# A change to a kernel

A Trainium2 kernel in Tile for eight cores. Each change is traced through the code before it is run; then its result is given, and at the end why.

## The inputs

From the reference program:

~~~python
D_MODEL = 1024
BATCH = 1
SEQ = 512
DEPTH = 1
HEAD_DIM = 64
A_HEADS = 8
A_KV_HEADS = 2
A_WINDOW = 128
B_HEADS = 8
B_KV_GROUPS = 2
CMP_BLOCK = 32
CMP_STRIDE = 16
CMP_HIDDEN = 256
SLC_BLOCK = 64
SLC_TOPK = 16
NSA_WINDOW = 512
NUM_BUCKETS = 32
MAX_DISTANCE = 128
D_FF = 2816
CONV_WIDTH = 3
Q_BLOCK = 128
EPS = 1e-6
NEG = -1e30
BIG = 1e30
A_Q_DIM = A_HEADS * HEAD_DIM
A_KV_DIM = A_KV_HEADS * HEAD_DIM
B_Q_DIM = B_HEADS * HEAD_DIM
B_KV_DIM = B_KV_GROUPS * HEAD_DIM
B_GATE_DIM = 3 * B_HEADS
IN_SPLITS = (A_Q_DIM, A_KV_DIM, A_KV_DIM, B_Q_DIM, B_KV_DIM, B_KV_DIM, B_KV_DIM, B_KV_DIM, B_KV_DIM, B_KV_DIM, B_GATE_DIM, D_MODEL, D_MODEL)
IN_DIM = sum(IN_SPLITS)
IN_OFFSETS = tuple(int(o) for o in np.cumsum(IN_SPLITS)[:-1])
kernel_name = 'hybrid_swa_nsa_convffn'
_drawn_inputs = setup_float32
def setup_float32(seed: int = 0) -> dict:
    key = jax.random.key(0)
    ks = jax.random.split(key, 20)
    f32 = jnp.float32
    def nrm(k, shape, scale):
        return jax.random.normal(k, shape, f32) * scale
    L, D = DEPTH, D_MODEL
    cmp_in = CMP_BLOCK * HEAD_DIM
    return {
        'x': nrm(ks[0], (BATCH, SEQ, D), 1.0),
        'norm_mix': 1.0 + nrm(ks[1], (L, D), 0.02),
        'w_in': nrm(ks[2], (L, D, IN_DIM), D ** -0.5),
        'attn_sinks': nrm(ks[3], (L, A_HEADS), 0.5),
        'cmp_pos_k': nrm(ks[4], (L, CMP_BLOCK, HEAD_DIM), 0.1),
        'cmp_w1_k': nrm(ks[5], (L, cmp_in, CMP_HIDDEN), cmp_in ** -0.5),
        'cmp_w2_k': nrm(ks[6], (L, CMP_HIDDEN, HEAD_DIM), CMP_HIDDEN ** -0.5),
        'cmp_pos_v': nrm(ks[7], (L, CMP_BLOCK, HEAD_DIM), 0.1),
        'cmp_w1_v': nrm(ks[8], (L, cmp_in, CMP_HIDDEN), cmp_in ** -0.5),
        'cmp_w2_v': nrm(ks[9], (L, CMP_HIDDEN, HEAD_DIM), CMP_HIDDEN ** -0.5),
        'w_up_a': nrm(ks[10], (L, A_Q_DIM, D), A_Q_DIM ** -0.5),
        'w_up_b': nrm(ks[11], (L, B_Q_DIM, D), B_Q_DIM ** -0.5),
        'w_out': nrm(ks[12], (L, D, D), D ** -0.5),
        'norm_ffn': 1.0 + nrm(ks[13], (L, D), 0.02),
        'w_ffn_in': nrm(ks[14], (L, D, 2 * D_FF), D ** -0.5),
        'conv_w': nrm(ks[15], (L, CONV_WIDTH, 2 * D_FF), CONV_WIDTH ** -0.5),
        'conv_b': nrm(ks[16], (L, 2 * D_FF), 0.01),
        'w_ffn_out': nrm(ks[17], (L, D_FF, D), D_FF ** -0.5),
        'rel_bias_table': nrm(ks[18], (NUM_BUCKETS, A_HEADS + B_HEADS), 0.5),
        'norm_final': 1.0 + nrm(ks[19], (D,), 0.02),
    }
def setup_float32(seed=0):
    import zlib
    import numpy as np
    out = dict(_drawn_inputs(seed))
    spreads = {}
    factors = {'norm_mix': 8.0,
     'attn_sinks': 51.86,
     'cmp_pos_k': 8.0,
     'cmp_pos_v': 10.525,
     'norm_ffn': 3.65,
     'conv_b': 7.658,
     'norm_final': 8.065}
    for name, (base, spread) in spreads.items():
        noise = np.random.default_rng([zlib.crc32(name.encode()), seed]).standard_normal(out[name].shape)
        drawn = base * np.exp(spread * noise) if base else spread * noise
        out[name] = __import__('jax').numpy.asarray(drawn.astype(out[name].dtype))
    for name, factor in factors.items():
        out[name] = (out[name] * factor).astype(out[name].dtype)
    return out
def setup_inputs():
    return {k: jnp.asarray(v).astype(jnp.bfloat16) for k, v in setup_float32(0).items()}
~~~

## The kernel

This version passes the check below. Parts that the changes do not touch are left out, as marked.

~~~python
import dataclasses
import math
import numpy as np
import ml_dtypes
from concourse import bass, mybir
AF = mybir.ActivationFunctionType
ALU = mybir.AluOpType
AX = mybir.AxisListType
BF = mybir.dt.bfloat16
F32 = mybir.dt.float32
HF = mybir.dt.float16
I32 = mybir.dt.int32
# ... lines 13 to 21 left out
def _constants():
    bf = ml_dtypes.bfloat16
    eye = np.eye(128, dtype=np.float32)
    anti = eye[::-1].copy()
    anti31 = np.zeros((128, 32), np.float32)
# ... lines 27 to 29 left out
    sel8 = (p[:, None] == p[None, :] % 8).astype(np.float32)
    cb = np.concatenate([eye, anti, anti31, sel8], axis=1).astype(bf)
    c64 = (p[:, None] % 64 == p[None, :] % 64).astype(np.float32) / 1024
    c8 = (p[:, None] // 8 == p[None, :] // 8).astype(np.float32) / 1024
    rows = (p >= 31).astype(np.float32)[:, None]
    cf = np.concatenate([c64, c8, rows], axis=1).astype(np.float32)
    oh = np.zeros((33, 2048), np.float32)
# ... lines 37 to 52 left out
        call = getattr(self._engine, name)
        def pinned(*args, **kwargs):
            return self._tc.keep_in_program_order(call(*args, **kwargs))
        return pinned
def kernel(tc, ins, outs):
    nc = tc.nc
    cb_np, cf_np, oh_np = _constants()
    cb_d = nc.inline_tensor(cb_np, "const_cb")
    cf_d = nc.inline_tensor(cf_np, "const_cf")
# ... lines 62 to 70 stand in the diff
    w_in = ins["w_in"][0].rearrange("(k p) n -> p k n", p=128)
    with (
        tc.sbuf_pool(name="c", bufs=1) as cp,
        tc.sbuf_pool(name="w", bufs=2) as wp,
        tc.sbuf_pool(name="w4", bufs=4) as wp4,
        tc.psum_pool(name="mm", bufs=4) as pmm,
        tc.psum_pool(name="pt", bufs=2) as ppt,
        tc.psum_pool(name="py", bufs=1) as ppy,
        tc.psum_pool(name="sm", bufs=1) as psm,
    ):
        every1 = cp.tile([128, 8, 512], HF, name="every1")
        gall = cp.tile([128, 8, 128], BF, name="gall")
        hidall = cp.tile([128, 8, 32], HF, name="hidall")
        yall = cp.tile([128, 8, 64], BF, name="yall")
        h2all = [cp.tile([128, 8, 8, 32], BF, name=f"h2all{h}") for h in range(2)]
        rsall = [cp.tile([128, 8, 128], BF, name=f"rsall{r}") for r in range(4)]
        ogall = [cp.tile([128, 8, 128], BF, name=f"ogall{r}") for r in range(4)]
        shared = [every1[:], gall[:], hidall[:], yall[:]] + [t[:] for t in h2all + rsall + ogall]
        zero = cp.tile([128, 512], BF, name="zero")
        DVE.memset(zero[:], 0.0)
# ... lines 91 to 135 stand in the diff
        gcol = cp.tile([128, 16], F32, name="gcol")
        identf = cp.tile([128, 128], F32, name="identf")
        ident16 = cp.tile([128, 128], HF, name="ident16")
        rbc = cp.tile([128, 512], F32, name="rbc")
        psr = psm.tile([128, 512], F32, name="sm")
        DVE.tensor_copy(identf[:], ident)
        DVE.tensor_copy(ident16[:], ident)
        def spread_rstd(t):
            PE.matmul(psr[:, 128 * t:128 * t + 128], lhsT=rstd[:, t:t + 1].to_broadcast([128, 128]), rhs=identf[:], start=True, stop=True)
        def gcols(o):
            ps = ppt.tile([128, 1024], BF, name="pst")
            PE.transpose(ps[:, 0:8], par[:, o // 8, :], ident[0:8, 0:8])
            DVE.tensor_copy(gcol[:, o:o + 8], ps[:, 0:8])
        for t in range(4):
            junk = wp.tile([128, 1024], BF, name="junk")
            ACT.activation(junk[:], xt[t][:], AF.Square, accum_out=ssq[:, t:t + 1])
            POOL.tensor_scalar(rstd[:, t:t + 1], ssq[:, t:t + 1], 1.0 / 1024, EPS, ALU.mult, ALU.add)
            POOL.tensor_tensor(rstd[:, t:t + 1], rstd[:, t:t + 1], half[:], ALU.pow)
            ps = ppt.tile([128, 1024], BF, name="pst")
            for k in range(8):
                PE.transpose(ps[:, 128 * k:128 * k + 128], xt[t][:, 128 * k:128 * k + 128], ident)
            DVE.tensor_copy(hT[:, :, 128 * t:128 * t + 128], ps[:].rearrange("p (k t) -> p k t", k=8))
            if t == 1:
                gcols(0)
# ... lines 160 to 167 stand in the diff
            for k in range(8):
                PE.matmul(psk[:], lhsT=wkvg[:, k, :], rhs=hT[:, k, :], start=k == 0, stop=k == 7)
                if k in (1, 3):
                    spread_rstd(2 + k // 2)
            ACT.copy(rbc[:], psr[:])
            mykv = cp.tile([128, 512], HF, name="mykv")
# ... lines 174 to 202 stand in the diff
            wfi = cp.tile([128, 8, 704], BF, name="wfi")
            wfo = cp.tile([128, 3, 1024], BF, name="wfo")
            cf = cp.tile([128, 257], F32, name="cf")
            c64, c8, rowmask = cf[:, 0:128], cf[:, 128:256], cf[:, 256:257]
            cw = cp.tile([4, 704], BF, name="cw")
            nf8 = cp.tile([8, 128], BF, name="nf8")
            xown = cp.tile([128, 512], BF, name="xown")
            wo = ins["w_out"][0].rearrange("(k p) n -> p k n", p=128)
            wf = ins["w_ffn_in"][0].rearrange("(k p) n -> p k n", p=128)
# ... lines 212 to 222 stand in the diff
            base = scr[:, :]
            def over(offset, ap):
                return bass.AP(tensor=base.tensor, offset=offset, ap=ap)
            SP.dma_start(out=biasA[:, 0:256], in_=over(640, [[1, 128], [1, 256]]))
            with nc.allow_non_contiguous_dma(reason="sink column"):
# ... lines 228 to 241 stand in the diff
            DVE.tensor_copy(posT[:], ps[:, 0:32])
            psh = [pmm.tile([128, 512], F32, name="ps") for _ in range(2)]
            hb = cp.tile([128, 1], F32, name="hb")
            for p in range(32):
                for i in range(2):
                    sl = slice(64 * i, 64 * i + 64)
                    PE.matmul(psh[i][sl, 32:33], lhsT=w1[sl, p, :], rhs=posT[sl, p:p + 1], start=p == 0, stop=p == 31)
# ... lines 249 to 288 stand in the diff
                n = 4 * len(slots)
                for i in range(n):
# ... lines 291 to 296 stand in the diff
            yps = ppy.tile([128, 512], F32, name="py")
            st = {}
            def stage_s(b, qt):
                q = slice(128 * qt, 128 * qt + 128)
                sps = pmm.tile([128, 512], F32, name="ps")
                if b == 0:
                    k0 = max(qt - 1, 0)
                    nb = qt + 1 - k0
                    n = 128 * nb + 1
                    PE.matmul(sps[:, n - 1:n], lhsT=anti, rhs=biasA[:, 256:257], start=True, stop=True)
                    PE.matmul(sps[:, 0:n - 1], lhsT=anti, rhs=biasA[:, 257 - n:256], start=True, stop=False)
                    rows, slot = slice(0, 64), 0
                else:
                    k0 = 0
                    nb = qt + 1
                    n = 128 * nb
                    PE.matmul(sps[:, 0:n], lhsT=anti, rhs=biasB[:, 512 - n:512], start=True, stop=False)
                    rows, slot = slice(64, 128), 1 + b
                PE.matmul(sps[:, 0:128 * nb], lhsT=qT[rows, q], rhs=kv[rows, slot, 128 * k0:128 * (k0 + nb)], start=False, stop=True)
                DVE.tensor_reduce(nmax[:, b, qt:qt + 1], sps[:, 0:n], axis=AX.X, op=ALU.max, negate=True)
                pr = wp4.tile([128, 512], HF, name="pr")
                ACT.activation(pr[:, 0:n], sps[:, 0:n], AF.Exp, bias=nmax[:, b, qt:qt + 1], accum_out=sums[:, b, qt:qt + 1])
                st[b, qt] = (k0, nb, pr)
            def scaled_ident(b, qt):
                dg = wp4.tile([128, 128], HF, name="dg")
                if b < 3:
                    DVE.reciprocal(rs[:, b, qt:qt + 1], sums[:, b, qt:qt + 1])
                if b == 0:
# ... lines 325 to 331 stand in the diff
                dg = st[b, qt, "d"]
                pst = ppt.tile([128, 512], F32, name="pst")
# ... lines 334 to 340 stand in the diff
                st[b, qt] = (k0, nb, prT)
            def stage_v(b, qt):
                k0, nb, prT = st[b, qt]
                o = yps[0:64, 128 * qt:128 * qt + 128] if b == 0 else yps[64:128, 128 * qt:128 * qt + 128]
                for i in range(nb):
                    PE.matmul(o, lhsT=V[:, 4 * b + k0 + i, :], rhs=prT[:, 128 * i:128 * i + 128],
                              start=i == 0 and (b == 0 or (b, qt) == (2, 0)), stop=i == nb - 1 and (b == 0 or (b, qt) == (1, 3)))
# ... lines 348 to 361 stand in the diff
            vc = cp.tile([32, 64], HF, name="vc")
            lcs = cp.tile([128, 4, 31], F32, name="lcs")
            pc = cp.tile([128, 4, 31], HF, name="pc")
# ... lines 365 to 371 stand in the diff
                psv = pmm.tile([128, 512], F32, name="ps")
                for jj in range(4):
                    PE.matmul(psv[0:31, 0:64], lhsT=hsel[64:128, jj, 0:31], rhs=w2[64:128, jj, :], start=jj == 0, stop=jj == 3)
                ACT.mul(vc[0:31, :], psv[0:31, 0:64], 0.5)
            def cmp_s():
                psx = pmm.tile([128, 512], F32, name="ps")
                for qt in range(4):
                    q = slice(128 * qt, 128 * qt + 128)
                    PE.matmul(psx[:, 32 * qt:32 * qt + 31], lhsT=biasC[:, q], rhs=anti31[0:31, 0:31], start=True, stop=False)
                    PE.matmul(psx[:, 32 * qt:32 * qt + 31], lhsT=qT[64:128, q], rhs=kc[64:128, 0:31], start=False, stop=True)
                lc = psx[:, 0:128].rearrange("p (t c) -> p t c", c=32)[:, :, 0:31]
                DVE.tensor_reduce(nmax[:, 3, :], lc, axis=AX.X, op=ALU.max, negate=True)
                DVE.tensor_tensor(lcs[:], lc, nmax[:, 3, :].unsqueeze(2).to_broadcast([128, 4, 31]), ALU.add)
                ACT.activation(pc[:], lcs[:], AF.Exp)
            def cmp_d():
                DVE.tensor_reduce(sums[:, 3, :], pc[:], axis=AX.X, op=ALU.add)
                DVE.reciprocal(rs[:, 3, :], sums[:, 3, :])
                for qt in range(4):
                    scaled_ident(3, qt)
            def cmp_t():
                pst = ppt.tile([128, 512], F32, name="pst")
                for qt in range(4):
                    PE.matmul(pst[0:31, 128 * qt:128 * qt + 128], lhsT=pc[:, qt, :], rhs=st[3, qt, "d"][:], start=True, stop=True)
                ACT.copy(pcT[0:31, :], pst[0:31, :])
# ... lines 396 to 413 stand in the diff
            cc.wait_inc(S[1], inc, acquire=[gall[:]])
            dummy2 = cp.tile([128, 1], F32, name="dummy2")
            def keep_warm(n):
                psw = psm.tile([128, 512], F32, name="sm")
                for _ in range(n):
                    PE.matmul(psw[:, 0:256], lhsT=zero[:, 0:128], rhs=zero[:, 0:256], start=True, stop=True)
            yT = cp.tile([128, 512], BF, name="yT")
            DVE.tensor_copy(yT[:, 0:256], yps[:, 0:256])
            ACT.copy(yT[:, 256:512], yps[:, 256:512])
            inc = cc.remote_dma_broadcast_einops(
                yall[:], yT[:], remote_sem=S[3], rearrange="R p (H S f) -> S p R (H f)", sizes={"f": 32, "H": 2})
            cc.wait_inc(S[3], inc, acquire=[yall[:]])
            hold(wout[0:1, 2, 0:1], yT[0:1, 0:1])
            SP.dma_start(out=wout[:, 2:5, :], in_=wo[:, 2:5, :])
            SP.dma_start(out=wout[:, 5:8, :], in_=wo[:, 5:8, :])
            SP.dma_start(out=wfi[:, :, 0:352], in_=wf[:, :, ds(352 * pid, 352)])
            SP.dma_start(out=wfi[:, :, 352:704], in_=wf[:, :, ds(2816 + 352 * pid, 352)])
            ACT.activation(dummy2[:], yT[:, 511:512], AF.Silu)
            ps = ppt.tile([128, 1024], BF, name="pst")
            cts = [(0, 128), (128, 128), (256, 96), (352, 128), (480, 128), (608, 96)]
            ccol = cp.tile([128, 6, 4], F32, name="ccol")
            DVE.memset(ccol[:], 0.0)
            for i, (o, n) in enumerate(cts):
                PE.transpose(ps[0:n, 4 * i:4 * i + 4], cw[:, o:o + n], ident[0:4, 0:4])
            for i0 in (0, 3):
                DVE.tensor_copy(ccol[:, i0:i0 + 2, :], ps[:, 4 * i0:4 * i0 + 8].rearrange("p (a b) -> p a b", b=4))
                DVE.tensor_copy(ccol[0:96, i0 + 2, :], ps[0:96, 4 * i0 + 8:4 * i0 + 12])
            psf = psm.tile([128, 512], F32, name="sm")
# ... lines 442 to 448 stand in the diff
            po = ppy.tile([128, 512], F32, name="py")
            for ch in range(2):
                cs = slice(4 * ch, 4 * ch + 4)
                pu = [pmm.tile([128, 512], F32, name="ps") for _ in range(2)]
                for c in range(4 * ch, 4 * ch + 4):
                    for r in range(8):
                        for a in range(2):
                            sl = slice(64 * a, 64 * a + 64)
                            PE.matmul(pu[a][:, 64 * (c % 4):64 * (c % 4) + 64], lhsT=wup[sl, r, 128 * c:128 * c + 128], rhs=yall[sl, r, :], start=r == 0, stop=r == 7)
                for a, m in ((0, ma), (1, mb)):
                    DVE.scalar_tensor_tensor(m[:, cs], gall[:, cs, 64 * a:64 * a + 64], 1.0, pu[a][:, 0:256].rearrange("p (c t) -> p c t", c=4), ALU.add, ALU.mult)
                DVE.tensor_tensor(mt[:, cs], ma[:, cs], mb[:, cs], ALU.add)
            for k in range(8):
                for hf in range(2):
                    PE.matmul(po[64 * hf:64 * hf + 64, :], lhsT=mt[:, k, :], rhs=wout[:, k, 512 * hf:512 * hf + 512], start=k == 0, stop=k == 7)
            x2 = cp.tile([128, 512], F32, name="x2")
            DVE.scalar_tensor_tensor(x2[:], po[:], 0.5, xown[:], ALU.mult, ALU.add)
            def row_rstd(src, cmat, name):
                junk = wp.tile([128, 1024], BF, name="junk")
# ... lines 468 to 474 stand in the diff
                s3 = cp.tile([128, 1], F32, name=name + "c")
                POOL.tensor_tensor(s3[:], s2[:], half[:], ALU.pow)
                return s3
            keep_warm(8)
            r2 = row_rstd(x2[:], c64, "n2")
            keep_warm(6)
            h2 = cp.tile([128, 512], BF, name="h2")
            DVE.tensor_scalar(h2[:], x2[:], r2[:], None, ALU.mult)
            pst = ppt.tile([128, 1024], BF, name="pst")
            for c in range(4):
                PE.transpose(pst[:, 128 * c:128 * c + 128], h2[:, 128 * c:128 * c + 128], ident)
            v = pst[:, 0:512].rearrange("p (c h H f) -> p h H c f", c=4, h=2, H=2)
            for H in range(2):
                h2s = cp.tile([128, 8, 32], BF, name=f"h2s{H}")
                for h in range(2):
                    DVE.tensor_tensor(h2s[:, 4 * h:4 * h + 4, :], v[:, h, H],
                                      gcol[:, 8 + 4 * h:12 + 4 * h].unsqueeze(2).to_broadcast([128, 4, 32]), ALU.mult)
                inc = cc.remote_dma_broadcast_einops(h2all[H][:], h2s[:], remote_sem=S[4 + H], repeat="R p k f -> S p R k f")
                cc.wait_inc(S[4 + H], inc, acquire=[h2all[H][:]])
            keep_warm(20)
            hold(wfo[0:1, 0, 0:1], h2s[0:1, 0, 0:1])
            SP.dma_start(out=wfo[:, 0:2, :], in_=wfod[0:256, :].rearrange("(c p) n -> p c n", p=128))
            SP.dma_start(out=wfo[0:96, 2, :], in_=wfod[256:352, :])
            for hf in range(2):
                SP.dma_start(out=xscr[:, 512 * hf:512 * hf + 512], in_=x2[64 * hf:64 * hf + 64, :])
            x2r = cp.tile([128, 4, 128], F32, name="x2r")
            xb = xscr[:, :]
            SP.dma_start(out=x2r[:], in_=bass.AP(tensor=xb.tensor, offset=0, ap=[[128, 128], [16384, 4], [1, 128]]))
# ... lines 503 to 570 stand in the diff
~~~

## The check

Each version is built for the chip and then run in the instruction-level simulator with its race detector on. The run must end, and the outputs must be finite and agree with the reference within bounds. A version can fail by a data race, a semaphore race, a deadlock, NaN or inf, wrong values, a read of memory that it has not written, or a refusal by the build. The simulator fills memory that was never written with NaN and refuses most reads of bytes that still belong to an earlier tile. Tile gives a tile its slot at its first write; tiles of one tag take their slots in the order in which the code first writes them, while other ready work may be reordered; a deadlock over slots is found when the kernel is built. The race detector takes semaphore waits and drains, with what follows from them, as order. Queue order serves between TensorE's matmuls and transposes, except in the row-tile case below; on another engine it does not order a compute instruction's write after an earlier compute instruction's read, whatever the distance. It also counts as data races, when nothing orders them, two engines on one PSUM bank and 32-partition quadrant, reads included; two matmuls from different row tiles of one tiling mode into one bank and quadrant; and two Pool instructions in which different Q7 cores both read or both write the same 16 partitions, the cores being counted from each operand's start partition. A wait on an engine's compute instruction covers its earlier compute instructions. Most reads of SBUF or PSUM bytes last written under another tensor's name are refused, padding included.

## Change 1, to the kernel above

~~~diff
--- before.py
+++ after.py
@@ -62,9 +62,6 @@
     oh_d = nc.inline_tensor(oh_np, "const_oh")
     scr = nc.dram_tensor("scr_bias", [2, 2048], BF)
     xscr = nc.dram_tensor("scr_x2", [64, 1024], F32)
-    pid = nc.partition_id()
-    g = pid // 4
-    j = pid % 4
     ds = bass.ds
     ACT, DVE, PE, SP, POOL = (_InOrder(tc, e) for e in (nc.scalar, nc.vector, nc.tensor, nc.sync, nc.gpsimd))
     x = ins["x"][0]
@@ -91,45 +88,45 @@
         psw = psm.tile([128, 512], F32, name="sm")
         for i in range(8):
             PE.matmul(psw[:], lhsT=zero[:, 0:128], rhs=zero[:], start=True, stop=True)
+        cb = cp.tile([128, 416], BF, name="cb")
+        SP.dma_start(out=cb[:, 0:128], in_=cb_d[:, 0:128])
+        ident, anti, anti31, sel8 = cb[:, 0:128], cb[:, 128:256], cb[:, 256:288], cb[:, 288:416]
+        xt = [cp.tile([128, 1024], BF, name=f"xt{t}") for t in range(4)]
+        for t in range(4):
+            SP.dma_start(out=xt[t][:], in_=x[128 * t:128 * t + 128, :])
+        par = cp.tile([8, 2, 128], BF, name="par")
+        ACT.dma_start(out=par[:, 0, :], in_=ins["norm_mix"][0].rearrange("(k p) -> k p", p=128))
         dummy = cp.tile([128, 2], F32, name="dummy")
         DVE.memset(dummy[:], 0.0)
         tab = cp.tile([33, 2], BF, name="tab")
         DVE.memset(tab[32:33, :], NEGV)
-        cb = cp.tile([128, 416], BF, name="cb")
-        SP.dma_start(out=cb[:, 0:128], in_=cb_d[:, 0:128])
-        ident, anti, anti31, sel8 = cb[:, 0:128], cb[:, 128:256], cb[:, 256:288], cb[:, 288:416]
-        xt = [cp.tile([128, 1024], BF, name=f"xt{t}") for t in range(4)]
-        par = cp.tile([8, 2, 128], BF, name="par")
-        ACT.dma_start(out=par[:, 0, :], in_=ins["norm_mix"][0].rearrange("(k p) -> k p", p=128))
-        for t in range(4):
-            (ACT if t == 2 else SP).dma_start(out=xt[t][:], in_=x[128 * t:128 * t + 128, :])
+        ACT.activation(dummy[:, 1:2], dummy[:, 0:1], AF.Exp)
+        half = cp.tile([128, 1], F32, name="half")
+        POOL.memset(half[:], -0.5)
+        pid = nc.partition_id()
+        g = pid // 4
+        j = pid % 4
         off = 512 + 64 * g + 256 * j + 512 * ((j + 3) // 4)
         swap = 128 * (j // 2)
         wkv = cp.tile([128, 8, 128], BF, name="wkv")
         SP.dma_start(out=wkv[:, :, 0:64], in_=w_in[:, :, ds(off + swap, 64)])
         SP.dma_start(out=wkv[:, :, 64:128], in_=w_in[:, :, ds(off + 128 - swap, 64)])
-        with nc.allow_non_contiguous_dma(reason="bias columns"):
-            ACT.dma_start(out=tab[0:32, :].unsqueeze(2), in_=ins["rel_bias_table"].rearrange("r (a c) -> r a c", a=2)[:, :, ds(pid, 1)])
-        ACT.activation(dummy[:, 1:2], dummy[:, 0:1], AF.Exp)
         wq = cp.tile([128, 8, 128], BF, name="wq")
         SP.dma_start(out=wq[:, :, 0:64], in_=w_in[:, :, ds(64 * pid, 64)])
         SP.dma_start(out=wq[:, :, 64:128], in_=w_in[:, :, ds(768 + 64 * pid, 64)])
+        with nc.allow_non_contiguous_dma(reason="bias columns"):
+            SP.dma_start(out=tab[0:32, :].unsqueeze(2), in_=ins["rel_bias_table"].rearrange("r (a c) -> r a c", a=2)[:, :, ds(pid, 1)])
+        oh = cp.tile([33, 2048], BF, name="oh")
+        SP.dma_start(out=oh[:], in_=oh_d[:, :])
+        pos = cp.tile([32, 128], BF, name="pos")
+        SP.dma_start(out=pos[:, 0:64], in_=ins["cmp_pos_k"][0])
+        SP.dma_start(out=pos[:, 64:128], in_=ins["cmp_pos_v"][0])
         w1 = cp.tile([128, 32, 64], BF, name="w1")
         w2 = cp.tile([128, 4, 64], BF, name="w2")
         for i, s in enumerate("kv"):
             sl = slice(64 * i, 64 * i + 64)
             SP.dma_start(out=w1[sl], in_=ins["cmp_w1_" + s][0].rearrange("(p d) h -> d p h", d=64)[:, :, ds(64 * j, 64)])
-        oh = cp.tile([33, 2048], BF, name="oh")
-        SP.dma_start(out=oh[:], in_=oh_d[:, :])
-        wg = cp.tile([128, 8, 4], BF, name="wg")
-        SP.dma_start(out=wg[:, :, 0:3], in_=w_in[:, :, ds(2048 + 3 * pid, 3)])
-        pos = cp.tile([32, 128], BF, name="pos")
-        SP.dma_start(out=pos[:, 0:64], in_=ins["cmp_pos_k"][0])
-        SP.dma_start(out=pos[:, 64:128], in_=ins["cmp_pos_v"][0])
         SP.dma_start(out=cb[:, 128:416], in_=cb_d[:, 128:416])
-        SP.dma_start(out=par[:, 1, :], in_=ins["norm_ffn"][0].rearrange("(k p) -> k p", p=128))
-        half = cp.tile([128, 1], F32, name="half")
-        POOL.memset(half[:], -0.5)
         ssq = cp.tile([128, 4], F32, name="ssq")
         rstd = cp.tile([128, 4], F32, name="rstd")
         hT = cp.tile([128, 8, 512], BF, name="hT")
@@ -160,8 +157,15 @@
             if t >= 2:
                 spread_rstd(t - 2)
         wkvg = cp.tile([128, 8, 128], HF, name="wkvg")
-        for k in range(8):
-            DVE.tensor_scalar(wkvg[:, k, :], wkv[:, k, :], gcol[:, k:k + 1], None, ALU.mult)
+        wqg = cp.tile([128, 8, 128], HF, name="wqg")
+        for wo_, w in ((wkvg, wkv), (wqg, wq)):
+            for k in range(8):
+                DVE.tensor_scalar(wo_[:, k, :], w[:, k, :], gcol[:, k:k + 1], None, ALU.mult)
+        hTg = cp.tile([128, 8, 512], BF, name="hTg")
+        def scale_rows(k):
+            POOL.tensor_scalar(hTg[:, k, :], hT[:, k, :], gcol[:, k:k + 1], None, ALU.mult)
+        for k in range(3):
+            scale_rows(k)
         with tc.collective(replica_groups=[list(range(8))], shared_outs=shared, sems=14) as cc:
             S = cc.sems
             psk = pmm.tile([128, 512], F32, name="ps")
@@ -174,29 +178,25 @@
             DVE.tensor_tensor(mykv[:], psk[:], rbc[:], ALU.mult)
             inc = cc.remote_dma_broadcast_einops(every1[:], mykv[:], remote_sem=S[0], repeat="R p f -> S p R f")
             cc.wait_inc(S[0], inc, acquire=[every1[:]])
-            wqg = cp.tile([128, 8, 128], HF, name="wqg")
-            for k in range(8):
-                DVE.tensor_scalar(wqg[:, k, :], wq[:, k, :], gcol[:, k:k + 1], None, ALU.mult)
+            for k in range(3, 8):
+                scale_rows(k)
+            psb = pmm.tile([128, 512], F32, name="ps")
+            for i in range(16):
+                PE.matmul(psb[:, 0:32].rearrange("p (h i) -> p i h", h=2)[:, i, :], lhsT=oh[:, 128 * i:128 * i + 128], rhs=tab[:], start=True, stop=True)
+            brT = cp.tile([128, 32], BF, name="brT")
+            DVE.tensor_copy(brT[:], psb[:, 0:32])
             psq = pmm.tile([128, 512], F32, name="ps")
-            for k in range(8):
-                PE.matmul(psq[:], lhsT=wqg[:, k, :], rhs=hT[:, k, :], start=k == 0, stop=k == 7)
-            DVE.tensor_tensor(wg[:, :, 0:3], wg[:, :, 0:3], gcol[:, 0:8].unsqueeze(2).to_broadcast([128, 8, 3]), ALU.mult)
+            for k in range(4):
+                PE.matmul(psq[:], lhsT=wqg[:, k, :], rhs=hT[:, k, :], start=k == 0, stop=False)
+            ps = ppt.tile([128, 1024], BF, name="pst")
+            PE.transpose(ps[0:32, 0:128], brT[:], ident)
+            brow = cp.tile([32, 128], BF, name="brow")
+            DVE.tensor_copy(brow[:], ps[0:32, 0:128])
+            for k in range(4, 8):
+                PE.matmul(psq[:], lhsT=wqg[:, k, :], rhs=hT[:, k, :], start=False, stop=k == 7)
             qT = cp.tile([128, 512], HF, name="qT")
             DVE.scalar_tensor_tensor(qT[:], psq[:], 0.125, rbc[:], ALU.mult, ALU.mult)
-            brow = cp.tile([2, 2048], BF, name="brow")
-            for i in range(4):
-                psb = pmm.tile([128, 512], F32, name="ps")
-                PE.matmul(psb[0:2, :], lhsT=tab[:], rhs=oh[:, 512 * i:512 * i + 512], start=True, stop=True)
-                ACT.copy(brow[:, 512 * i:512 * i + 512], psb[0:2, :])
-            psn = psm.tile([128, 512], F32, name="sm")
-            for t in range(4):
-                for k in range(8):
-                    PE.matmul(psn[:, 4 * t:4 * t + 3], lhsT=hT[:, k, 128 * t:128 * t + 128], rhs=wg[:, k, 0:3], start=k == 0, stop=k == 7)
-            gate = cp.tile([128, 4, 3], F32, name="gate")
-            DVE.tensor_tensor(gate[:], psn[:, 0:16].rearrange("p (t c) -> p t c", c=4)[:, :, 0:3],
-                              rstd[:].unsqueeze(2).to_broadcast([128, 4, 3]), ALU.mult)
-            ACT.activation(gate[:], gate[:], AF.Tanh, scale=0.5)
-            DVE.tensor_scalar(gate[:], gate[:], 0.5, 0.5, ALU.mult, ALU.add)
+            wg = cp.tile([128, 8, 4], BF, name="wg")
             wgab = cp.tile([128, 8, 256], BF, name="wgab")
             wup = cp.tile([128, 8, 1024], BF, name="wup")
             wout = cp.tile([128, 8, 1024], BF, name="wout")
@@ -212,11 +212,9 @@
             wfod = ins["w_ffn_out"][0]
             def hold(dst, src):
                 DVE.tensor_copy(dst, src)
-            SP.dma_start(out=scr[:, :], in_=brow[:])
-            hold(wgab[0:1, 0, 0:1], qT[0:1, 0:1])
-            hold(wgab[0:1, 0, 128:129], qT[0:1, 0:1])
-            SP.dma_start(out=wgab[:, :, 0:128], in_=w_in[:, :, ds(2072 + 128 * pid, 128)])
-            SP.dma_start(out=wgab[:, :, 128:256], in_=w_in[:, :, ds(3096 + 128 * pid, 128)])
+            SP.dma_start(out=scr[:, :].rearrange("h (i p) -> (h i) p", p=128), in_=brow[:])
+            hold(wg[0:1, 0, 0:1], mykv[0:1, 0:1])
+            SP.dma_start(out=wg[:, :, 0:3], in_=w_in[:, :, ds(2048 + 3 * pid, 3)])
             biasB = cp.tile([128, 512], BF, name="biasB")
             biasA = cp.tile([128, 257], BF, name="biasA")
             biasC = cp.tile([31, 512], BF, name="biasC")
@@ -228,14 +226,16 @@
                 SP.dma_start(out=biasA[:, 256:257], in_=ins["attn_sinks"][0:1, ds(pid, 1)].to_broadcast([128, 1]))
             SP.dma_start(out=biasB[:], in_=over(2048, [[1, 128], [1, 512]]))
             SP.dma_start(out=biasC[:], in_=over(2048 + 1024, [[16, 31], [1, 512]]))
-            SP.dma_start(out=cf[:], in_=cf_d[:, :])
             for i, s in enumerate("kv"):
                 sl = slice(64 * i, 64 * i + 64)
                 SP.dma_start(out=w2[sl], in_=ins["cmp_w2_" + s][0].rearrange("(j h) d -> h j d", h=64))
+            SP.dma_start(out=wgab[:, :, 0:128], in_=w_in[:, :, ds(2072 + 128 * pid, 128)])
+            SP.dma_start(out=wgab[:, :, 128:256], in_=w_in[:, :, ds(3096 + 128 * pid, 128)])
+            SP.dma_start(out=cf[:], in_=cf_d[:, :])
+            SP.dma_start(out=par[:, 1, :], in_=ins["norm_ffn"][0].rearrange("(k p) -> k p", p=128))
             wua = ins["w_up_a"][0].rearrange("(r d) n -> d r n", d=64)
             wub = ins["w_up_b"][0].rearrange("(r d) n -> d r n", d=64)
             SP.dma_start(out=wup[0:64, 0:4], in_=wua[:, 0:4])
-            gcols(8)
             ps = ppt.tile([128, 1024], BF, name="pst")
             PE.transpose(ps[:, 0:32], pos[:], ident[0:32, 0:32])
             posT = cp.tile([128, 32], BF, name="posT")
@@ -249,40 +249,11 @@
             for i in range(2):
                 sl = slice(64 * i, 64 * i + 64)
                 DVE.tensor_copy(hb[sl, :], psh[i][sl, 32:33])
+            psw = psm.tile([128, 512], F32, name="sm")
+            for _ in range(6):
+                PE.matmul(psw[:], lhsT=zero[:, 0:128], rhs=zero[:], start=True, stop=True)
             kv = cp.tile([128, 4, 512], HF, name="kv")
             DVE.tensor_copy(kv[:], every1[:, ds(4 * g, 4), :])
-            psh = [pmm.tile([128, 512], F32, name="ps") for _ in range(2)]
-            for p in range(32):
-                for i in range(2):
-                    sl = slice(64 * i, 64 * i + 64)
-                    k1 = kv[sl, 1, p:p + 1]
-                    win = dataclasses.replace(k1, ap=[list(k1.ap[0]), [16, 31]])
-                    PE.matmul(psh[i][sl, 0:31], lhsT=w1[sl, p, :], rhs=win, start=p == 0, stop=p == 31)
-            hx = cp.tile([128, 32], F32, name="hx")
-            DVE.memset(hx[:, 31:32], 0.0)
-            for i in range(2):
-                sl = slice(64 * i, 64 * i + 64)
-                DVE.tensor_scalar(hx[sl, 0:31], psh[i][sl, 0:31], hb[sl, :], None, ALU.add)
-            hy = cp.tile([128, 32], F32, name="hy")
-            DVE.tensor_tensor(hy[:], hx[:], hx[:], ALU.mult)
-            DVE.tensor_scalar(hy[:], hy[:], 0.044715, 1.0, ALU.mult, ALU.add)
-            DVE.tensor_tensor(hy[:], hy[:], hx[:], ALU.mult)
-            ACT.activation(hy[:], hy[:], AF.Tanh, scale=math.sqrt(2 / math.pi))
-            hid = cp.tile([128, 32], HF, name="hid")
-            DVE.scalar_tensor_tensor(hid[:], hy[:], 1.0, hx[:], ALU.add, ALU.mult)
-            inc = cc.remote_dma_broadcast_einops(hidall[:], hid[:], remote_sem=S[2], repeat="R p f -> S p R f")
-            cc.wait_inc(S[2], inc, acquire=[hidall[:]])
-            hold(wup[0:1, 4, 0:1], hid[0:1, 0:1])
-            POOL.tensor_tensor(wgab[:], wgab[:], gcol[:, 0:8].unsqueeze(2).to_broadcast([128, 8, 256]), ALU.mult)
-            SP.dma_start(out=wup[0:64, 4:8], in_=wua[:, 4:8])
-            SP.dma_start(out=wup[64:128], in_=wub)
-            SP.dma_start(out=cw[0:3, :].rearrange("p (u c) -> p u c", u=2), in_=ins["conv_w"][0].rearrange("p (u c) -> p u c", u=2)[:, :, ds(352 * pid, 352)])
-            SP.dma_start(out=cw[3:4, :].rearrange("p (u c) -> p u c", u=2), in_=ins["conv_b"][0:1].rearrange("p (u c) -> p u c", u=2)[:, :, ds(352 * pid, 352)])
-            SP.dma_start(out=nf8[:], in_=ins["norm_final"].rearrange("(k p) -> k p", p=128))
-            for hf in range(2):
-                for H in range(2):
-                    SP.dma_start(out=xown[64 * hf + 32 * H:64 * hf + 32 * H + 32, :], in_=x[ds(256 * H + 32 * pid, 32), 512 * hf:512 * hf + 512])
-            SP.dma_start(out=wout[:, 0:2, :], in_=wo[:, 0:2, :])
             V = cp.tile([128, 12, 64], HF, name="V")
             for sl, slots, b0 in ((slice(64, 128), (0,), 0), (slice(0, 64), (2, 3), 4)):
                 ps = ppt.tile([128, 1024], HF, name="pst")
@@ -291,6 +262,24 @@
                     t = i % 4
                     PE.transpose(ps[:, 64 * i:64 * i + 64], kv[sl, slots[i // 4], 128 * t:128 * t + 128], ident16[sl, sl])
                 ACT.copy(V[:, b0:b0 + n, :], ps[:, 0:64 * n].rearrange("p (a d) -> p a d", d=64))
+            psh = [pmm.tile([128, 512], F32, name="ps") for _ in range(2)]
+            for p in range(32):
+                for i in range(2):
+                    sl = slice(64 * i, 64 * i + 64)
+                    k1 = kv[sl, 1, p:p + 1]
+                    win = dataclasses.replace(k1, ap=[list(k1.ap[0]), [16, 31]])
+                    PE.matmul(psh[i][sl, 0:31], lhsT=w1[sl, p, :], rhs=win, start=p == 0, stop=p == 31)
+            psn = pmm.tile([128, 512], F32, name="ps")
+            for t in range(4):
+                for k in range(8):
+                    PE.matmul(psn[:, 4 * t:4 * t + 3], lhsT=hTg[:, k, 128 * t:128 * t + 128], rhs=wg[:, k, 0:3], start=k == 0, stop=k == 7)
+            gate = cp.tile([128, 4, 3], F32, name="gate")
+            def nsa_gates():
+                DVE.tensor_tensor(gate[:], psn[:, 0:16].rearrange("p (t c) -> p t c", c=4)[:, :, 0:3],
+                                  rstd[:].unsqueeze(2).to_broadcast([128, 4, 3]), ALU.mult)
+                ACT.activation(gate[:], gate[:], AF.Tanh, scale=0.5)
+                DVE.tensor_scalar(gate[:], gate[:], 0.5, 0.5, ALU.mult, ALU.add)
+                DVE.tensor_tensor(gate[:, 0, 0:1], gate[:, 0, 0:1], rowmask, ALU.mult)
             nmax = cp.tile([128, 4, 4], F32, name="nmax")
             sums = cp.tile([128, 4, 4], F32, name="sums")
             rs = cp.tile([128, 4, 4], F32, name="rs")
@@ -325,7 +314,7 @@
                     DVE.tensor_scalar(dg[:], ident16[:], rs[:, 0, qt:qt + 1], None, ALU.mult)
                 else:
                     gi = b % 3
-                    DVE.tensor_scalar(dg[:], ident16[:], rs[:, b, qt:qt + 1], gate[:, qt, gi:gi + 1], ALU.mult, ALU.mult)
+                    POOL.tensor_scalar(dg[:], ident16[:], rs[:, b, qt:qt + 1], gate[:, qt, gi:gi + 1], ALU.mult, ALU.mult)
                 st[b, qt, "d"] = dg
             def stage_t(b, qt):
                 k0, nb, pr = st[b, qt]
@@ -334,7 +323,7 @@
                 for i in range(nb):
                     PE.matmul(pst[:, 128 * i:128 * i + 128], lhsT=pr[:, 128 * i:128 * i + 128], rhs=dg[:], start=True, stop=True)
                 prT = wp4.tile([128, 512], HF, name="prT")
-                if nb != 2:
+                if qt % 2:
                     ACT.copy(prT[:, 0:128 * nb], pst[:, 0:128 * nb])
                 else:
                     DVE.tensor_copy(prT[:, 0:128 * nb], pst[:, 0:128 * nb])
@@ -348,14 +337,44 @@
             order = [(0, qt) for qt in range(4)]
             for qt in range(4):
                 order += [(2, qt), (1, qt)]
+            hx = cp.tile([128, 32], F32, name="hx")
+            DVE.memset(hx[:, 31:32], 0.0)
+            for i in range(2):
+                sl = slice(64 * i, 64 * i + 64)
+                DVE.tensor_scalar(hx[sl, 0:31], psh[i][sl, 0:31], hb[sl, :], None, ALU.add)
+            hy = cp.tile([128, 32], F32, name="hy")
+            hid = cp.tile([128, 32], HF, name="hid")
+            DVE.tensor_tensor(hy[:], hx[:], hx[:], ALU.mult)
+            DVE.tensor_scalar(hy[:], hy[:], 0.044715, 1.0, ALU.mult, ALU.add)
+            DVE.tensor_tensor(hy[:], hy[:], hx[:], ALU.mult)
+            ACT.activation(hy[:], hy[:], AF.Tanh, scale=math.sqrt(2 / math.pi))
+            stage_s(*order[0])
+            DVE.scalar_tensor_tensor(hid[:], hy[:], 1.0, hx[:], ALU.add, ALU.mult)
+            inc = cc.remote_dma_broadcast_einops(hidall[:], hid[:], remote_sem=S[2], repeat="R p f -> S p R f")
+            cc.wait_inc(S[2], inc, acquire=[hidall[:]])
+            hold(wup[0:1, 4, 0:1], hid[0:1, 0:1])
+            SP.dma_start(out=wup[0:64, 4:8], in_=wua[:, 4:8])
+            SP.dma_start(out=wup[64:128], in_=wub)
+            SP.dma_start(out=cw[0:3, :].rearrange("p (u c) -> p u c", u=2), in_=ins["conv_w"][0].rearrange("p (u c) -> p u c", u=2)[:, :, ds(352 * pid, 352)])
+            SP.dma_start(out=cw[3:4, :].rearrange("p (u c) -> p u c", u=2), in_=ins["conv_b"][0:1].rearrange("p (u c) -> p u c", u=2)[:, :, ds(352 * pid, 352)])
+            SP.dma_start(out=nf8[:], in_=ins["norm_final"].rearrange("(k p) -> k p", p=128))
+            for hf in range(2):
+                for H in range(2):
+                    SP.dma_start(out=xown[64 * hf + 32 * H:64 * hf + 32 * H + 32, :], in_=x[ds(256 * H + 32 * pid, 32), 512 * hf:512 * hf + 512])
+            SP.dma_start(out=wout[:, 0:2, :], in_=wo[:, 0:2, :])
+            stage_s(*order[1])
+            nsa_gates()
             gmine = cp.tile([128, 2, 512], BF, name="gmine")
-            DVE.tensor_tensor(gate[:, 0, 0:1], gate[:, 0, 0:1], rowmask, ALU.mult)
-            def project_gate(a):
-                psg = psm.tile([128, 512], F32, name="sm")
-                for k in range(8):
-                    PE.matmul(psg[:], lhsT=wgab[:, k, 128 * a:128 * a + 128], rhs=hT[:, k, :], start=k == 0, stop=k == 7)
+            gst = {}
+            def project_gate(n):
+                a, k0 = divmod(n, 4)
+                if k0 == 0:
+                    gst[a] = psm.tile([128, 512], F32, name="sm")
+                for k in (2 * k0, 2 * k0 + 1):
+                    PE.matmul(gst[a][:], lhsT=wgab[:, k, 128 * a:128 * a + 128], rhs=hTg[:, k, :], start=k == 0, stop=k == 7)
+            def finish_gate(a):
                 gt = wp.tile([128, 512], F32, name="gt")
-                DVE.tensor_tensor(gt[:], psg[:], rbc[:], ALU.mult)
+                DVE.tensor_tensor(gt[:], gst[a][:], rbc[:], ALU.mult)
                 ACT.activation(gmine[:, a, :], gt[:], AF.Tanh, scale=0.5)
             hsel = cp.tile([128, 4, 32], HF, name="hsel")
             kc = cp.tile([128, 32], HF, name="kc")
@@ -365,7 +384,7 @@
             pcT = cp.tile([32, 512], HF, name="pcT")
             def cmp_kv():
                 DVE.tensor_copy(hsel[:], hidall[:, ds(4 * g, 4), :])
-                psc = psm.tile([128, 512], F32, name="sm")
+                psc = pmm.tile([128, 512], F32, name="ps")
                 for jj in range(4):
                     PE.matmul(psc[64:128, 0:31], lhsT=w2[0:64, jj, :], rhs=hsel[0:64, jj, 0:31], start=jj == 0, stop=jj == 3)
                 ACT.mul(kc[64:128, 0:31], psc[64:128, 0:31], 0.5)
@@ -396,18 +415,24 @@
             def cmp_v():
                 for qt in range(4):
                     PE.matmul(yps[64:128, 128 * qt:128 * qt + 128], lhsT=vc[0:31, :], rhs=pcT[0:31, 128 * qt:128 * qt + 128], start=False, stop=False)
-            extra = {6: cmp_kv, 7: lambda: project_gate(0), 8: cmp_s, 9: cmp_d, 10: cmp_t, 11: cmp_v, 12: lambda: project_gate(1)}
+            extra = {5: cmp_kv, 6: cmp_s, 7: cmp_d, 8: cmp_t, 9: cmp_v}
             for i in range(len(order) + 3):
-                if i < len(order):
+                if 2 <= i < len(order):
                     stage_s(*order[i])
                 if 0 <= i - 1 < len(order):
                     scaled_ident(*order[i - 1])
+                if 3 <= i < 11:
+                    project_gate(i - 3)
                 if 0 <= i - 2 < len(order):
                     stage_t(*order[i - 2])
                 if 0 <= i - 3 < len(order):
                     stage_v(*order[i - 3])
                 if i in extra:
                     extra[i]()
+                if i in (6, 10):
+                    finish_gate(i // 8)
+                if i == 10:
+                    gcols(8)
             inc = cc.remote_dma_broadcast_einops(
                 gall[:], gmine[:].rearrange("p a t -> p (a t)"), remote_sem=S[1],
                 rearrange="R p (q S f) -> S p R (q f)", sizes={"f": 32, "q": 4})
@@ -442,7 +467,7 @@
             PE.matmul(psf[:, 0:128], lhsT=sel8[0:8, :], rhs=nf8[:], start=True, stop=True)
             gfin = cp.tile([128, 128], F32, name="gfin")
             DVE.tensor_copy(gfin[:], psf[:, 0:128])
-            keep_warm(16)
+            keep_warm(6)
             mt = cp.tile([128, 8, 64], BF, name="mt")
             ma = wp.tile([128, 512], F32, name="gt")[:].rearrange("p (c t) -> p c t", c=8)
             mb = wp.tile([128, 512], F32, name="gt")[:].rearrange("p (c t) -> p c t", c=8)
@@ -468,7 +493,7 @@
                 n = src.shape[-1]
                 s1 = cp.tile([128, 1], F32, name=name + "a")
                 ACT.activation(junk[:, 0:n], src, AF.Square, accum_out=s1[:])
-                pn = psm.tile([128, 512], F32, name="sm")
+                pn = ppy.tile([128, 512], F32, name="py")
                 PE.matmul(pn[:, 0:1], lhsT=cmat, rhs=s1[:], start=True, stop=True)
                 s2 = cp.tile([128, 1], F32, name=name + "b")
                 DVE.tensor_scalar(s2[:], pn[:, 0:1], EPS, None, ALU.add)
@@ -503,68 +528,87 @@
             ug = cp.tile([128, 6, 514], BF, name="ug")
             DVE.memset(ug[:, :, 0:2], 0.0)
             z = cp.tile([128, 3, 2, 2, 128], BF, name="z")
-            def ffn_in(H, c):
-                cv = []
+            cs = {}
+            def unit_in(H, c):
                 for u in range(2):
                     i = 3 * u + c
                     o, n = cts[i]
                     pf = pmm.tile([128, 512], F32, name="ps")
                     for k in range(8):
                         PE.matmul(pf[0:n, 0:256], lhsT=wfi[:, k, o:o + n], rhs=h2all[H][:, :, k, :], start=k == 0, stop=k == 7)
-                    if u:
-                        ACT.copy(ug[0:n, i, 2 + 256 * H:258 + 256 * H], pf[0:n, 0:256])
-                    else:
-                        DVE.tensor_copy(ug[0:n, i, 2 + 256 * H:258 + 256 * H], pf[0:n, 0:256])
+                    ACT.copy(ug[0:n, i, 2 + 256 * H:258 + 256 * H], pf[0:n, 0:256])
                     c0 = wp.tile([128, 256], F32, name=f"c0{u}")
                     ACT.activation(c0[0:n], pf[0:n, 0:256], AF.Identity, scale=ccol[0:n, i, 2:3], bias=ccol[0:n, i, 3:4])
                     DVE.scalar_tensor_tensor(c0[0:n], ug[0:n, i, 1 + 256 * H:257 + 256 * H], ccol[0:n, i, 1:2], c0[0:n], ALU.mult, ALU.add)
                     c1 = wp.tile([128, 256], F32, name=f"c1{u}")
                     DVE.scalar_tensor_tensor(c1[0:n], ug[0:n, i, 256 * H:256 + 256 * H], ccol[0:n, i, 0:1], c0[0:n], ALU.mult, ALU.add)
-                    cv.append(c1)
+                    cs[H, c, u] = c1
+            def unit_z(H, c):
+                n = cts[c][1]
                 sg = wp.tile([128, 256], F32, name="sg")
-                ACT.activation(sg[0:n], cv[1][0:n], AF.Silu)
+                ACT.activation(sg[0:n], cs[H, c, 1][0:n], AF.Silu)
                 DVE.tensor_tensor(z[0:n, c, H].rearrange("p t (s f) -> p s t f", s=8),
-                                  cv[0][0:n].rearrange("p (s t f) -> p s t f", s=8, t=2),
+                                  cs[H, c, 0][0:n].rearrange("p (s t f) -> p s t f", s=8, t=2),
                                   sg[0:n].rearrange("p (s t f) -> p s t f", s=8, t=2), ALU.mult)
-            def ffn_out(r):
+            po_ = {}
+            def out_mm(r, cc_):
                 H, tt = r // 2, r % 2
+                for hf in range(2):
+                    if 0 in cc_:
+                        po_[r, hf] = ppt.tile([128, 512], F32, name="pst") if r == 3 else pmm.tile([128, 512], F32, name="ps")
+                    for c in cc_:
+                        n = cts[c][1]
+                        PE.matmul(po_[r, hf][:], lhsT=z[0:n, c, H, tt, :], rhs=wfo[0:n, c, 512 * hf:512 * hf + 512], start=c == 0, stop=c == 2)
+            def out_send(r):
                 fo = wp.tile([128, 1024], BF, name="fo")
-                for hf in range(2):
-                    pf = pmm.tile([128, 512], F32, name="ps")
-                    for c in range(3):
-                        n = cts[c][1]
-                        PE.matmul(pf[:], lhsT=z[0:n, c, H, tt, :], rhs=wfo[0:n, c, 512 * hf:512 * hf + 512], start=c == 0, stop=c == 2)
-                    if hf:
-                        ACT.copy(fo[:, 512:1024], pf[:])
-                    else:
-                        DVE.tensor_copy(fo[:, 0:512], pf[:])
+                DVE.tensor_copy(fo[:, 0:512], po_[r, 0][:])
+                ACT.copy(fo[:, 512:1024], po_[r, 1][:])
                 inc = cc.remote_dma_broadcast_einops(
                     rsall[r][:], fo[:], remote_sem=S[6 + r], rearrange="R (S f) (ch c) -> S (f ch) R c", sizes={"ch": 8, "S": 8})
                 cc.wait_inc(S[6 + r], inc, acquire=[rsall[r][:]])
-            def finish(r):
-                red = ppt.tile([128, 512], F32, name="pst")
+            x3 = {}
+            def fin_a(r):
+                red = psm.tile([128, 512], F32, name="sm")
                 for R in range(8):
                     PE.matmul(red[:, 0:128], lhsT=ident, rhs=rsall[r][:, R, :], start=R == 0, stop=R == 7)
-                x3 = wp.tile([128, 128], F32, name="x3")
-                DVE.tensor_tensor(x3[:], red[:, 0:128], x2r[:, r, :], ALU.add)
-                s3 = row_rstd(x3[:], c8, f"f{r}")
+                x3[r] = cp.tile([128, 128], F32, name=f"x3{r}")
+                DVE.tensor_tensor(x3[r][:], red[:, 0:128], x2r[:, r, :], ALU.add)
+            def fin_b(r):
+                s3 = row_rstd(x3[r][:], c8, f"f{r}")
                 og = wp.tile([128, 128], BF, name="og")
-                DVE.scalar_tensor_tensor(og[:], x3[:], s3[:], gfin[:], ALU.mult, ALU.mult)
+                DVE.scalar_tensor_tensor(og[:], x3[r][:], s3[:], gfin[:], ALU.mult, ALU.mult)
                 inc = cc.remote_dma_broadcast_einops(ogall[r][:], og[:], remote_sem=S[10 + r], repeat="R p c -> S p R c")
                 cc.wait_inc(S[10 + r], inc, acquire=[ogall[r][:]])
                 H, tt = r // 2, r % 2
                 dst = outs[0][0].rearrange("(H s t f) d -> H t s (f d)", H=2, s=8, t=2)[H, tt].rearrange("s (p c) -> p s c", c=128)
                 SP.dma_start(out=dst, in_=ogall[r][:])
-            for c in range(3):
-                ffn_in(0, c)
-            ffn_in(1, 0)
-            ffn_out(0)
-            ffn_out(1)
-            ffn_in(1, 1)
-            ffn_in(1, 2)
-            finish(0)
-            ffn_out(2)
-            ffn_out(3)
-            finish(1)
-            finish(2)
-            finish(3)
+            unit_in(0, 0)
+            unit_in(0, 1)
+            unit_z(0, 0)
+            unit_in(0, 2)
+            unit_z(0, 1)
+            unit_in(1, 0)
+            unit_z(0, 2)
+            out_mm(0, (0, 1, 2))
+            out_send(0)
+            unit_in(1, 1)
+            unit_z(1, 0)
+            out_mm(1, (0, 1, 2))
+            out_send(1)
+            unit_in(1, 2)
+            unit_z(1, 1)
+            out_mm(2, (0, 1))
+            out_mm(3, (0, 1))
+            unit_z(1, 2)
+            fin_a(0)
+            out_mm(2, (2,))
+            out_send(2)
+            fin_b(0)
+            out_mm(3, (2,))
+            out_send(3)
+            fin_a(1)
+            fin_b(1)
+            fin_a(2)
+            fin_b(2)
+            fin_a(3)
+            fin_b(3)
~~~

### Trace

1. Hunks in order.
 - `pid`, `g`, `j` move below the first loads.
 - The load order changes. `tab[0:32]` and `xt[2]` go to SP, `par[:, 1, :]` loads later, `wg` moves down.
 - `wqg` is computed earlier. A new `hTg` [128,8,512] BF is written on POOL by `scale_rows`.
 - `psb` becomes one pmm tile holding 16 small matmuls, followed by `brT`, a transpose and `brow` [32,128]. `psq` is split 4+4. The scaling of `wg` and `wgab` is dropped.
 - The `scr` store is reshaped and the `hold`s on `wgab` go. `wg` gets a hold on `mykv`.
 - V precedes the compression matmuls. `psn` moves from sm to pmm, and `nsa_gates` becomes a function.
 - `dg` for b>0 moves to POOL, and the `prT` copy is chosen by `qt % 2`.
 - `stage_s` 0 and 1 move before the loop. `project_gate` is cut into 8 pieces, `psc` moves to pmm, `extra` is renumbered 5..9, and `gcols(8)` runs at i=10.
 - `keep_warm` is 6. `pn` moves to the py bank.
 - The FFN is split into `unit_in`, `unit_z`, `out_mm`, `out_send`, `fin_a`, `fin_b`. r=3 uses pst banks, and `x3` becomes four cp tiles.

2. `pid` and loads. The first use of `j` and `g` is `off = 512 + ...`, after their new definition, and `kv` and `hsel` come later still. `tab` row 32 is memset and rows 0..31 are loaded, so all 33 rows are written. `gcols(0)` reads `par[:, 0, :]`, loaded by ACT. `gcols(8)` reads row 1, loaded before the loop. The first reader of `gcol[:, 8:16]` is now `h2s`, after i=10. Closed.

3. Bias rows. For i=0 the output is columns 0 and 16 of `psb`, for i=7 columns 7 and 23, for i=15 columns 15 and 31, so all of 0:32 is written. Each matmul has `start=True`. By the Trainium skill's PSUM page this clears bits of the bank and leaves data, and none of these columns is accumulated again. Column 16h+i at partition p holds head h at position 128i+p. After the transpose, `brow[16h+i, p]` is that value. The store `"h (i p) -> (h i) p"` puts it at `scr[h, 128i+p]`, the old layout. The rounding to BF happens once, as before.

4. Norm weights. Is any product scaled twice or not at all? `psn` and `gst` use `hTg` with raw `wg` and `wgab`, while `psq` uses `hT` with `wqg`. The scale is applied exactly once in each. `hTg` k=0..2 are written before the collective, k=3..7 inside it, and `psn` reads k=0..7 afterwards. All Pool operands start at partition 0, so each Q7 core keeps its own 16 partitions. `wg[..., 3]` is never loaded, but only `0:3` is read.

5. POOL `dg`. The operands are `ident16`, `rs` and `gate`, all SBUF. Both pointer scalars are F32, and no PSUM reaches POOL. `gate` is complete after `nsa_gates()`, before b>0 first arrives at i=5 (`order[4]`). `rowmask` comes from `cf`, loaded earlier.

6. Slots of `dg` (4). At i=7 `scaled_ident(order[6])` writes dg6, then `cmp_d` writes c0..c3. c0, c1 and c2 take the other three slots. c3 waits for dg6, released by `stage_t(order[6])` at i=8. dg7 is issued on POOL before that and waits for c0, released by `cmp_t` at i=8. Does PE need dg7 before `cmp_t`? The PE order at i=8 is `stage_s(8)`, `project_gate(5)`, `stage_t(6)`, `stage_v(5)`, `cmp_t`. The first reader of dg7 is `stage_t(7)` at i=9. So PE reaches `cmp_t`, c3 comes after `stage_t(6)`, and dg7 follows. DVE is not held, as these writes are on POOL. No cycle.

7. Bank sm. Uses in order: the warm-up `psw`, `psr` (read by `ACT.copy(rbc...)`), `psw`, `gst[0]` (i=3..6, k=0..7), `finish_gate(6//8=0)`, `gst[1]` (i=7..10), `finish_gate(10//8=1)`. At n=0 `k` is 0,1, at n=3 it is 6,7 with stop. `gst[1]` first writes at i=7, after the release at i=6. The former sm users in this interval, `psn` and `psc`, now sit in pmm. `psf`, `keep_warm` and `red` follow one by one.

8. Bank mm (4). After `psq` come two `psh` for `hb`, two for the window, and `psn`. The fourth live slot serves `stage_s(0)`, since the `hb` pair is read before. `hx` frees the window pair, and `stage_s(1)` needs no more than that. `nsa_gates` then frees `psn`. `psc` uses row tile 0 in a slot that an earlier `sps` used. Could the two run together? The slot is reissued only after DVE and ACT have read `sps`, and they waited for its matmuls.

9. `yps`. Only `(2,0)` at i=0 starts the quadrants of rows 64:128. It runs in `stage_v(order[4])` at i=7. `cmp_v` is now at i=9, still after it, and stop is at `(1,3)`. `vc` is made at i=5, `pcT` at i=8. The b=0 groups touch rows 0:64, other quadrants, and each is consecutive. The sums stay whole.

10. py bank: `yps` is copied into `yT`, `po` is read into `x2`, then `pn` for n2, then `pn` for f0..f3. Each is read before the next write in program order.

11. FFN slots. `c1{u}` has two slots. (0,0) and (0,1) live together, `unit_z(0,0)` precedes `unit_in(0,2)`, and the pattern repeats to `unit_in(1,2)` after `unit_z(1,0)`. `ug` for H=1 reads columns 256,257, written for H=0. `out_mm(2,(0,1))` holds two pmm banks, `out_mm(3,(0,1))` both pst banks. Until `out_send(3)` nothing else asks for either: `fin_a(0)` uses sm, `fin_b(0)` py. c=2 continues with `start=False` on banks no other group touched. `fin_a(0)` waits on S[6], filled by every core's `out_send(0)`, which needs nothing later. No cycle across cores.

12. Sends. The collective keeps `sems=14`; each `wait_inc` keeps its own index S[0]..S[13] and its `acquire`. `hid` is sent after `stage_s(0)`, which does not need `hidall`. Its reader `hsel` comes at i=5.

13. Space, bytes per partition, rounded to 32. Shared tiles 36352. From `zero` through `rbc` 34848, total 71200. `wkvg` to `wg` 14720, total 85920. `wgab` to `xown` 58016, total 143936. Biases through `rs` 8576, total 152512. `hx` through `pcT` 4608, total 157120. `dummy2` through `x3` 20608, total 177728. Pool w: junk 4096, gt 4096, c0/c1 8192, sg 2048, fo 4096, og 512, total 200768. Pool w4: 9216, total 209984. The SBUF page gives about 208 KiB usable, 212992. About 3000 bytes remain, so it fits on the printed tiles; reserves could narrow that.

14. Forecast. No fault was found. The riskiest new access is dg7 on POOL waiting for c0, and it closes because `cmp_t` on PE precedes `stage_t(7)`. The remaining doubts are the narrow SBUF margin and the collective's own engine waits, which are not printed. The version should pass.

Verdict before the run: it passes the check (chance of passing: 80 in 100).

### Result

The version passed the check.

## Why change 1 passed

A near version deadlocked:

~~~text
concourse.bass_interp.DeadlockException: Deadlock detected!
Tile sm_736 (needed by I-737, InstMatmult from kernel.py::55) is waiting for a slot of tag 'sm' (without tag= or offset=, a tile's tag is its name) of pool 'sm' (bufs=1); all of that tag's slots are held by sm_640.
If the tiles on a line above must be live at the same time, raise bufs= for their tag or give some of them another tag.
Core 0, ins I-738, InstMatmult from kernel.py::55 deadlocked waiting for instruction I-737, InstMatmult from kernel.py::55 to start in instruction I-738
[cut]
~~~

From that version to this one:

~~~diff
--- before.py
+++ after.py
@@ -430,5 +430,5 @@
                 if i in extra:
                     extra[i]()
-                if i in (7, 11):
+                if i in (6, 10):
                     finish_gate(i // 8)
                 if i == 10:
~~~

The riskiest place is pool `sm`, with `bufs=1`. `gst[0]` and `gst[1]` need its only slot in turn. `project_gate(i - 3)` runs for i = 3 to 10. Pieces 0 to 3 fill `gst[0]` at i = 3 to 6, and piece 4 opens `gst[1]` at i = 7. `if i in (6, 10):` with `finish_gate(i // 8)` makes DVE read `gst[0]` before that, so the slot is free.

The near version has `(7, 11)`. There the only reader of `gst[0]` is issued after the first write of `gst[1]` in the same trip. PE is kept in program order, so `stage_t(*order[5])` stands behind the blocked matmul. `order[5]` is (1, 0), so by `if qt % 2:` its copy is on DVE, ahead of `finish_gate(0)`. PE waits for the slot, DVE waits for PE.

The message reports a tile of tag 'sm' waiting while `sm_640` holds the slot. Likely `sm_736` is `gst[1]` and `sm_640` is `gst[0]`; it names no variables. The rule comes from the message and the settled Tile behaviour: a slot is taken at first write, and the holder must be released first.

Tile found the deadlock while building, so no program reaches a chip.

The trace in hindsight. The forecast was right. Step 7 decided it: it placed "`gst[1]` first writes at i=7, after the release at i=6", which is the order that the near version breaks. Step 14 instead named `dg7` as the riskiest access. That chain also closes as step 6 says, since `cmp_t` at i=8 precedes `stage_t` of `order[7]` at i=9.

The byte sums of step 13 recount to 209984 against about 208 KiB.

The pass settles two doubts left open in steps 13 and 14: the SBUF margin and the collective's waits. `wait_inc` by default holds no engine, and later accesses of the `acquire=` buffers wait. The pass says nothing about a run on a chip.

To carry over. When a computation that fills a one-slot PSUM tile is cut into pieces across loop trips, check that the last reader of one tile is issued before the next tile's first write. Where the engines are kept in program order, also check that this reader does not sit behind work that the blocked engine still owes.
